# A change to a kernel

A Trainium2 kernel in Tile for eight cores. Each change is traced through the code before it is run; then its result is given, and at the end why.

## The inputs

From the reference program:

~~~python
D_MODEL = 1024
BATCH = 1
SEQ = 256
DEPTH = 1
GRID_W = 64
N_DIFF_HEADS = 4
DIFF_HEAD_DIM = 64
DIFF_V_DIM = 2 * DIFF_HEAD_DIM
ROPE_THETA = 500000.0
ROPE_DIM = DIFF_HEAD_DIM // 4
Q_BLOCK = 128
N_NA_HEADS = 8
NA_HEAD_DIM = 64
NA_KR_MAX = 8
NA_KC = 16
A_QK_W = N_DIFF_HEADS * 2 * DIFF_HEAD_DIM
A_V_W = N_DIFF_HEADS * DIFF_V_DIM
B_W = N_NA_HEADS * NA_HEAD_DIM
IN_W = 2 * A_QK_W + A_V_W + 3 * B_W + 2 * D_MODEL
PEER_HEADS = 8
PEER_N_KEYS = 128
PEER_N_EXPERTS = PEER_N_KEYS * PEER_N_KEYS
PEER_QUERY_DIM = 256
PEER_TOPK = 16
PEER_TOKEN_BLOCK = 128
EPS = 1e-6
kernel_name = "hybrid_diffattn_natten_peer_block"
_drawn_inputs = setup_float32
def setup_float32(seed: int = 0) -> dict:
    key = jax.random.key(0)
    ks = jax.random.split(key, 20)
    f32 = jnp.float32
    nrm = lambda k, shape, scale: jax.random.normal(k, shape, f32) * scale
    return {
        "x": nrm(ks[0], (BATCH, SEQ, D_MODEL), 1.0),
        "w_in": nrm(ks[1], (DEPTH, D_MODEL, IN_W), D_MODEL ** -0.5),
        "w_proj_a": nrm(ks[2], (DEPTH, A_V_W, D_MODEL), A_V_W ** -0.5),
        "w_proj_b": nrm(ks[3], (DEPTH, B_W, D_MODEL), B_W ** -0.5),
        "w_out": nrm(ks[4], (DEPTH, D_MODEL, D_MODEL), D_MODEL ** -0.5),
        "norm_mix": 1.0 + nrm(ks[5], (DEPTH, D_MODEL), 0.02),
        "norm_ffn": 1.0 + nrm(ks[6], (DEPTH, D_MODEL), 0.02),
        "norm_final": 1.0 + nrm(ks[7], (D_MODEL,), 0.02),
        "lambda_q1": nrm(ks[8], (DEPTH, DIFF_HEAD_DIM), 0.1),
        "lambda_k1": nrm(ks[9], (DEPTH, DIFF_HEAD_DIM), 0.1),
        "lambda_q2": nrm(ks[10], (DEPTH, DIFF_HEAD_DIM), 0.1),
        "lambda_k2": nrm(ks[11], (DEPTH, DIFF_HEAD_DIM), 0.1),
        "diff_subln": 1.0 + nrm(ks[12], (DEPTH, DIFF_V_DIM), 0.02),
        "na_rpb": nrm(ks[13], (DEPTH, N_NA_HEADS, 2 * NA_KR_MAX - 1, 2 * NA_KC - 1), 0.1),
        "peer_w_query": nrm(ks[14], (DEPTH, D_MODEL, PEER_HEADS * PEER_QUERY_DIM), D_MODEL ** -0.5),
        "peer_sub_keys": nrm(ks[15], (DEPTH, PEER_HEADS, 2, PEER_N_KEYS, PEER_QUERY_DIM // 2), (PEER_QUERY_DIM // 2) ** -0.5),
        "peer_u": nrm(ks[16], (DEPTH, PEER_N_EXPERTS, D_MODEL), D_MODEL ** -0.5),
        "peer_v": nrm(ks[17], (DEPTH, PEER_N_EXPERTS, D_MODEL), 0.5),
    }
def setup_float32(seed=0):
    import zlib
    import numpy as np
    out = dict(_drawn_inputs(seed))
    spreads = {}
    factors = {'norm_final': 2.866, 'lambda_k1': 4.413, 'lambda_q2': 4.713}
    for name, (base, spread) in spreads.items():
        noise = np.random.default_rng([zlib.crc32(name.encode()), seed]).standard_normal(out[name].shape)
        drawn = base * np.exp(spread * noise) if base else spread * noise
        out[name] = __import__('jax').numpy.asarray(drawn.astype(out[name].dtype))
    for name, factor in factors.items():
        out[name] = (out[name] * factor).astype(out[name].dtype)
    return out
def setup_inputs():
    return {k: jnp.asarray(v).astype(jnp.bfloat16) for k, v in setup_float32(0).items()}
~~~

## The kernel

This version passes the check below. Parts that the changes do not touch are left out, as marked.

~~~python
import ml_dtypes
import numpy as np
import concourse.bass as bass
from concourse import mybir
BF = mybir.dt.bfloat16
F16 = mybir.dt.float16
F32 = mybir.dt.float32
I32 = mybir.dt.int32
U32 = mybir.dt.uint32
ACT = mybir.ActivationFunctionType
ALU = mybir.AluOpType
AX = mybir.AxisListType
ENG = mybir.EngineType
EPS = 1e-6
NEG = -1.0e30
LOWEST = -3.0e38
PE_TURNED = ((3, 0), (3, 1), (6, 0), (6, 1))
def input_shard_spec():
    s = ("core_a", "core_b", "hbm")
    return {"peer_u": (None, s, None), "peer_v": (None, s, None), "w_proj_b": (None, None, s)}
def _rope_tables():
    inv = 500000.0 ** (-np.arange(0, 16, 2, dtype=np.float64) / 16.0)
    tok = np.concatenate([np.arange(0, 256, 2), np.arange(1, 256, 2)])
    ang = tok[None, :].astype(np.float64) * inv[:, None]
    c = np.concatenate([np.cos(ang)] * 2).astype(np.float32)
    s = np.concatenate([np.sin(ang)] * 2).astype(np.float32)
    return np.stack([np.concatenate([-0.125 * c[:, h * 128:h * 128 + 128], c, -0.125 * s[:, h * 128:h * 128 + 128], s], axis=1)
                     for h in range(2)])
def _consts():
    p = np.arange(128)
    ident = np.eye(128)
    rot = np.zeros((128, 128))
    for m in (0, 64):
        for i in range(8):
            rot[m + 8 + i, m + i] = -1.0
            rot[m + i, m + 8 + i] = 1.0
    selo = np.zeros((128, 2, 32))
    for o in range(2):
        selo[p, o, o * 16 + p % 16] = 1.0
    perm = np.zeros((128, 32))
    perm[np.arange(32), np.arange(32) % 2 * 16 + np.arange(32) // 2] = 1.0
    hm128 = np.repeat((p[:, None] // 16 == np.arange(8)[None]).astype(float), 16, axis=1)
    sel16 = (p[:, None] % 16 == np.arange(16)[None]).astype(float)
    iota = np.tile(np.arange(128.0), (128, 1))
    psel = np.zeros((128, 2, 32))
    keep = np.zeros((128, 2, 32))
    for r in range(64):
        c = 63 - r
        psel[r, c % 2, c // 2] = -1.0
        cs = min(max(c - 8, 0), 48)
        kc = np.arange(64)
        keep[r] = ((kc >= cs) & (kc < cs + 16)).astype(float).reshape(32, 2).T
    out = np.where(keep > 0, 0.0, NEG)
    first = [ident, rot, psel.reshape(128, 64), keep.reshape(128, 64), out.reshape(128, 64)]
    rest = [selo.reshape(128, 64), sel16, perm, hm128, iota]
    return [np.concatenate(a, axis=1).astype(ml_dtypes.bfloat16) for a in (first, rest)]
def kernel(tc, ins, outs):
    nc = tc.nc
    out = outs[0]
    pid = nc.partition_id()
    head = pid // 2
    par = pid % 2
    groups = [list(range(8))]
    c1, c2 = _consts()
    cst_d = nc.inline_tensor(c1, name="k_consts")
    cst2_d = nc.inline_tensor(c2, name="k_consts2")
    rope_d = nc.inline_tensor(_rope_tables(), name="k_rope")
    blk_d = nc.inline_tensor(np.tile(np.eye(16, dtype=np.float32), (8, 8)), name="k_blk")
    with tc.tile_pool(name="big", bufs=1) as bigp, tc.tile_pool(name="e", bufs=1) as ep, \
         tc.tile_pool(name="a", bufs=1) as ap, \
         tc.psum_pool(name="ps", bufs=4) as pp, tc.psum_pool(name="pt", bufs=3) as pt, \
         tc.psum_pool(name="ph", bufs=1) as ph, \
         tc.tile_pool(name="dr", bufs=1, space=bass.MemoryType.DRAM) as dp, \
         nc.allow_low_precision("bf16 matmul operands"), \
         nc.allow_non_contiguous_dma("weight slices"), \
         tc.manual_schedule(engines={ENG.PE, ENG.DVE, ENG.Activation, ENG.Pool, ENG.SP}):
        V, S, G = nc.vector, nc.scalar, nc.gpsimd
        def T(shape, dt=F32, name=None):
            return ap.tile(shape, dt, name=name)
        spot = {"early": 0, "late": 0}
        def _place(kind, shape, dt, name):
            size = int(np.prod(shape[1:])) * (2 if dt == BF else 4)
            at = spot[kind]
            spot[kind] += -(-size // 64) * 64
            return ep.tile(shape, dt, name=name, offset=at)
        def E(shape, dt=F32, name=None):
            return _place("early", shape, dt, name)
        def L(shape, dt=F32, name=None):
            size = int(np.prod(shape[1:])) * (2 if dt == BF else 4)
            at = spot["late"]
            spot["late"] += size
            assert spot["late"] <= 32768
            return bigp.tile(shape, dt, name=name, offset=at)
        def M(shape, dt, name, at):
            return ep.tile(shape, dt, name=name, offset=at)
        def PS(dt=F32, shape=None):
            return pp.tile(shape or [128, 512], dt, name="ps", tag="ps")
        def PT(dt=F32, shape=None):
            return pt.tile(shape or [128, 512], dt, name="pt", tag="pt")
# ... lines 100 to 106 left out
        prec = [T([128, 1024], BF, "prec0"), T([128, 896], BF, "prec1a"), T([128, 128], BF, "prec1b")]
        fin = [T([128, 1024], BF, f"fin{n}") for n in range(2)]
        rall = T([128, 1], F32, "rall")
        cc_cm = tc.collective(replica_groups=groups, sems=15+1,
                              shared_outs=[t[:] for t in (yall, yallb, mrec, *x2, rsall, rmsg, *grec[0], *grec[1], *prec, *fin, rall)])
        cc = cc_cm.__enter__()
        s_y, s_m, s_x0, s_x1, s_r, s_e0, s_g0, s_g0b, s_g1, s_g1b, s_p0, s_p1, s_p2, s_f0, s_f1, s_yb = cc.sems
        bulk_ = []
        def after(d, first):
            tc.add_manual_dep(d.ins, first.ins.name,
                              mybir.DependencyInfo(mybir.DependencyClass.Sync, mybir.DependencyReason.DATA),
                              reason="keep the queue short")
        def bulk(out, in_, depth=2, behind=None):
            outs_, ins_ = (out, in_) if isinstance(out, list) else ([out], [in_])
            ds = [nc.sync.dma_start(out=o, in_=i) for o, i in zip(outs_, ins_)]
            if len(bulk_) >= depth:
                after(ds[0], bulk_[-depth])
            if behind is not None:
                after(ds[0], behind)
            d = ds[-1]
            bulk_.append(d)
        tick = T([128, 8], F32, "tick")
        def sent(n):
            return G.memset(tick[:, n:n + 1], 0.0)
        V.memset(tick[:], 0.0)
        S.activation(out=tick[:, 7:8], in_=tick[:, 7:8], func=ACT.Exp)
        xd = ins["x"][0].rearrange("(x j) d -> j x d", j=2)
        xs = [E([128, 1024], BF, f"xs{t}") for t in range(2)]
        nc.sync.dma_start(out=xs[0][:], in_=xd[0])
        nc.sync.dma_start(out=xs[1][:], in_=xd[1])
        cb = T([128, 448], BF, "cb")
        S.dma_start(out=cb[:], in_=cst_d[:, :])
# ... lines 139 to 147 left out
        S.dma_start(out=gro[8:9, :], in_=ins["diff_subln"][0:1, :])
        S.dma_start(out=gffn[:], in_=ins["norm_ffn"][0, :].rearrange("(p c) -> p c", c=8))
# ... lines 150 to 158 left out
        wg = E([128, 8, 256], BF, "wg")
        nc.sync.dma_start(out=wk_a[:], in_=win[:, :, bass.ds(head * 128 + 512, 128)])
        nc.sync.dma_start(out=wq_a[:], in_=win[:, :, bass.ds(head * 128, 128)])
        rope = E([128, 768], F32, "rope")
        V.memset(rope[:, 0:128], -0.125)
        V.memset(rope[:, 128:384], 1.0)
        V.memset(rope[:, 384:768], 0.0)
        for m in (0, 64):
            nc.sync.dma_start(out=rope[m:m + 16, :], in_=rope_d[bass.ds(par, 1), :, :].rearrange("a p f -> (a p) f"))
        nbias = E([64, 7, 64], BF, "nbias")
        rpw = bass.AP(ins["na_rpb"][:].tensor, 76, [[465, 8], [1, 64], [31, 7], [1, 64]])
        nc.sync.dma_start(out=nbias[:], in_=rpw[bass.ds(pid, 1)].rearrange("a p r k -> (a p) r k"))
        nc.sync.dma_start(out=wqk_b[:, :, 0:64], in_=win[:, :, bass.ds(pid * 64 + 1536, 64)])
        nc.sync.dma_start(out=wqk_b[:, :, 64:128], in_=win[:, :, bass.ds(pid * 64 + 2048, 64)])
        nc.sync.dma_start(out=wv[:, :, 0:128], in_=win[:, :, bass.ds(head * 128 + 1024, 128)])
        nc.sync.dma_start(out=wv[:, :, 128:192], in_=win[:, :, bass.ds(pid * 64 + 2560, 64)])
        nc.sync.dma_start(out=wg[:, :, 0:128], in_=win[:, :, bass.ds(pid * 128 + 3072, 128)])
        nc.sync.dma_start(out=wg[:, :, 128:256], in_=win[:, :, bass.ds(pid * 128 + 4096, 128)])
        wpa = T([128, 4, 128], BF, "wpa")
        nc.sync.dma_start(out=wpa[:], in_=ins["w_proj_a"][0].rearrange("(c p) n -> p c n", p=128)[:, :, bass.ds(pid * 128, 128)])
        wpb = T([128, 4, 128], BF, "wpb")
        nc.sync.dma_start(out=wpb[:], in_=ins["w_proj_b"][0].rearrange("(p c) n -> p c n", c=4))
        wo = T([128, 1024], BF, "wo")
        nc.sync.dma_start(out=wo[:], in_=ins["w_out"][0, bass.ds(pid * 128, 128), :])
        nc.sync.dma_start(out=cb2[:], in_=cst2_d[:, :])
        wq = T([128, 8, 256], BF, "wq")
        skn = E([128, 2, 128], BF, "skn")
        nc.sync.dma_start(out=skn[:], in_=ins["peer_sub_keys"][0, bass.ds(pid, 1)].rearrange("h q (k b) d -> (h q k) b d", b=2))
        uts = [bigp.tile([128, 2, 4, 128, 2], BF, name=f"ut{n}", offset=32768 + n * 4096) for n in range(8)]
        vts = [M([128, 2, 1024], BF, f"vt{n}", n * 4096) for n in range(8)]
# ... lines 189 to 191 left out
        def load_u(n, behind=None, ks=(0, 1), depth=2):
            if ks[0] == 0:
                us[n] = bigp.tile([128, 2, 1024], BF, name=f"us{n}", offset=n * 4096)
            if (n, ks[0]) in PE_TURNED:
                bulk(us[n][:, ks[0]:ks[-1] + 1], ins["peer_u"][0].rearrange("(i j) d -> j i d", j=128)[:, n * 2 + ks[0]:n * 2 + ks[-1] + 1, :],
                     behind=behind, depth=depth)
                return
            bulk([us[n][a * 32:a * 32 + 32, ks[0]:ks[-1] + 1].rearrange("p k (b f) -> p (k b) f", b=4) for a in range(4)],
                 [bass.AP(ud, (n * 2 + ks[0]) * 131072 + a * 256, [[1024, 32], [32768, len(ks) * 4], [1, 256]]) for a in range(4)],
                 behind=behind, depth=depth)
        def load_v(n, behind=None):
            bulk(vts[n][:], vd[:, n * 2:n * 2 + 2, :], behind=behind)
        def turn_u(n, ks=(0, 1)):
            for k in ks:
                if (n, k) in PE_TURNED:
                    tp = PS(BF, [128, 8, 128])
                    for c in range(8):
                        nc.tensor.transpose(tp[:, c, :], us[n][:, k].rearrange("p (d c) -> p c d", c=8)[:, c], ident)
                    S.copy(out=uts[n][:, k].rearrange("p c e two -> p (c e two)"), in_=tp[:].rearrange("p c e -> p (c e)"))
                    continue
                V.transpose(out=uts[n][:, k].rearrange("p c e two -> p (c e two)").bitcast(U32).rearrange("p (c b j) -> p c b j", c=4, b=4),
                            in_=us[n][:, k].bitcast(U32).rearrange("p (b i c) -> p c b i", b=4, c=4))
# ... lines 214 to 217 left out
        hn = ph.tile([128, 512], F32, name="hn")
        def keep_warm(n):
            for _ in range(n):
                nc.tensor.matmul(hn[:], lhsT=warm[:, 0:128], rhs=warm[:], start=True, stop=True)
        keep_warm(9)
        halfn = T([128, 32], F32, "halfn")
        G.memset(halfn[:], -0.5)
# ... lines 225 to 227 left out
        S.activation(out=junk[:], in_=xs[0][:], func=ACT.Square, scale=1.0 / 32, accum_out=ssx[:, 0:1])
        V.scalar_tensor_tensor(out=junk2[:, 0:512], in0=xs[1][:, 0:512], scalar=1.0 / 1024, in1=xs[1][:, 0:512],
                               op0=ALU.mult, op1=ALU.mult, accum_out=ssx[:, 1:2])
        S.activation(out=junk2[:, 512:1024], in_=xs[1][:, 512:1024], func=ACT.Square, scale=1.0 / 32, accum_out=ssx[:, 2:3])
        rsx = T([128, 2], F32, "rsx")
        for t in range(2):
            if t == 0:
                G.tensor_scalar(out=rsx[:, 0:1], in0=ssx[:, 0:1], scalar1=EPS, scalar2=None, op0=ALU.add)
            else:
                V.tensor_scalar(out=rsx[:, 1:2], in0=ssx[:, 1:2], scalar1=ssx[:, 2:3], scalar2=EPS, op0=ALU.add, op1=ALU.add)
            G.tensor_tensor(out=rsx[:, t:t + 1], in0=rsx[:, t:t + 1], in1=halfn[:, 0:1], op=ALU.pow)
# ... lines 239 to 259 left out
        for t in range(2):
            V.tensor_scalar(out=xn[t][:], in0=xs[t][:], scalar1=rsx[:, t:t + 1], scalar2=None, op0=ALU.mult)
            if t == 1:
                gm = T([128, 9], F32, "gm")
# ... lines 264 to 267 left out
        for t in range(2):
            for c in range(8):
                nc.tensor.transpose(tps[c // 2][:, c % 2, t * 128:(t + 1) * 128], xn[t][:, c * 128:(c + 1) * 128], ident)
        keep_warm(4)
        for c4 in range(4):
            tp = tps[c4]
            if c4 % 2 == 0:
                V.tensor_tensor(out=xnT[:, c4 * 2:c4 * 2 + 2, :], in0=tp[:],
                                in1=gm32[:, c4 * 2:c4 * 2 + 2].unsqueeze(2).to_broadcast([128, 2, 256]), op=ALU.mult)
            else:
                for c in range(2):
                    S.activation(out=xnT[:, c4 * 2 + c, :], in_=tp[:, c, :], func=ACT.Copy,
# ... lines 280 to 292 left out
        S.copy(out=qkT[:, 128:384], in_=kps[:, 0:256])
        V.tensor_tensor(out=t1[:, 128:384], in0=kps[:, 0:256], in1=rope[:, 128:384], op=ALU.mult)
        krp, qrp = PS(), PS()
        nc.tensor.matmul(krp[:, 0:256], lhsT=rot, rhs=qkT[:, 128:384], start=True, stop=True)
        S.copy(out=qkT[:, 0:128], in_=qps[:, 0:128])
        nq = PT(F32, [64, 256])
        nk = PT(F32, [64, 256])
        def na_proj(dst, h, cs):
            for c in cs:
                nc.tensor.matmul(dst[:], lhsT=wqk_b[:, c, h * 64:(h + 1) * 64], rhs=xnT[:, c, :],
                                 start=c == 0, stop=c == 7)
# ... lines 304 to 308 left out
        V.tensor_tensor(out=t2[:, 128:384], in0=krp[:, 0:256], in1=rope[:, 512:768], op=ALU.mult)
        V.tensor_tensor(out=t1[:, 0:128], in0=qps[:, 0:128], in1=rope[:, 0:128], op=ALU.mult)
        V.tensor_tensor(out=t2[:, 0:128], in0=qrp[:, 0:128], in1=rope[:, 384:512], op=ALU.mult)
        V.tensor_tensor(out=qkr[:], in0=t1[:], in1=t2[:], op=ALU.add)
        nqT = E([64, 256], BF, "nqT")
        S.mul(out=nqT[:], in_=nq[:], mul=-0.125)
# ... lines 315 to 323 left out
        V.tensor_reduce(out=mnd[:, 0:1], in_=sd[0][:, 0:256], axis=AX.X, op=ALU.min)
        V.tensor_reduce(out=mnd[:, 1:2], in_=sd[1][:, 0:256], axis=AX.X, op=ALU.min)
# ... lines 326 to 329 left out
        V.tensor_copy(out=nkT[:], in_=nk[:])
        V.tensor_reduce(out=ls[:], in_=prod[:], axis=AX.X, op=ALU.add)
        S.activation(out=ls[:], in_=ls[:], func=ACT.Exp)
# ... lines 333 to 340 left out
        def v_proj(t, cs=range(8)):
            for c in cs:
                nc.tensor.matmul(vps[t][:, 0:192], lhsT=xnT[:, c, t * 128:(t + 1) * 128],
                                 rhs=wv[:, c, :], start=c == 0, stop=c == 7)
# ... lines 345 to 350 left out
        V.reciprocal(out=rzd[:], in_=zd[:])
        for j in range(2):
            V.tensor_reduce(out=mnn[:, j:j + 1], in_=sn[:, j * 256:(j + 1) * 256], axis=AX.X, op=ALU.min)
        V.scalar_tensor_tensor(out=neglam[:], in0=ls[:, 1:2], scalar=-0.2, in1=ls[:, 0:1], op0=ALU.add, op1=ALU.subtract)
        cmix = T([128, 1], F32, "cmix")
        V.scalar_tensor_tensor(out=cmix[:], in0=zd[:, 0:1], scalar=neglam[:], in1=rzd[:, 1:2],
                               op0=ALU.mult, op1=ALU.mult)
        V.tensor_scalar(out=ed[:, 1, :], in0=ed[:, 1, :], scalar1=cmix[:], scalar2=None, op0=ALU.mult)
        edS = E([128, 2, 2, 128], BF, "edS")
        def turn_d(m):
            edT = PT(BF, [128, 2, 128])
            for t in range(2):
                nc.tensor.transpose(edT[:, t, :], ed[:, m, t * 128:(t + 1) * 128], ident)
            V.tensor_copy(out=edS[:, m], in_=edT[:])
# ... lines 365 to 380 left out
        V.tensor_copy(out=enS[:], in_=enT[:])
# ... lines 382 to 390 left out
        V.reciprocal(out=rzn[:], in_=zn[:])
        sso = T([128, 1], F32, "sso")
        S.activation(out=junk[:, 0:128], in_=op_[:, 0:128], func=ACT.Square, scale=rzd[:, 0:1], accum_out=sso[:])
        G.tensor_scalar(out=sso[:], in0=sso[:], scalar1=1.0 / 128, scalar2=EPS, op0=ALU.mult, op1=ALU.add)
        G.tensor_tensor(out=sso[:], in0=sso[:], in1=halfn[:, 0:1], op=ALU.pow)
        V.scalar_tensor_tensor(out=y[:, 128:256].rearrange("p (a b) -> p a b", a=2),
                               in0=opn[:, 0:128].rearrange("p (a b) -> p a b", a=2), scalar=0.5,
                               in1=rzn[:].unsqueeze(2).to_broadcast([128, 2, 64]), op0=ALU.mult, op1=ALU.mult)
        rz4 = T([128, 1], F32, "rz4")
        V.tensor_scalar(out=rz4[:], in0=rzd[:, 0:1], scalar1=0.4, scalar2=None, op0=ALU.mult)
        gps = PT()
        def gate(g, cs):
            for c in cs:
                nc.tensor.matmul(gps[:, g * 256:(g + 1) * 256], lhsT=wg[:, c, g * 128:(g + 1) * 128], rhs=xnT[:, c, :],
                                 start=c == 0, stop=c == 7)
# ... lines 406 to 410 left out
        V.tensor_copy(out=ymb[:], in_=yPb[:])
# ... lines 412 to 417 left out
        V.tensor_scalar(out=y[:, 0:128], in0=op_[:, 0:128], scalar1=sso[:], scalar2=rz4[:], op0=ALU.mult, op1=ALU.mult)
        yP = PS(BF, [128, 128])
        nc.tensor.transpose(yP[:], y[:, 0:128], ident)
        ym = T([128, 128], BF, "ym")
        S.activation(out=ym[:], in_=yP[:], func=ACT.Copy, scale=gm[:, 8:9])
        inc = cc.remote_dma_broadcast_einops(yall[:], ym[:], remote_sem=s_y, repeat="R p f -> S p R f")
        cc.wait_inc(s_y, inc, acquire=[yall[:]])
        gate(1, range(8))
        tg = T([128, 2, 256], F32, "tg")
        S.activation(out=tg[:], in_=gps[:].rearrange("p (a b) -> p a b", a=2), func=ACT.Tanh, scale=0.5)
        y_sent = sent(0)
        load_u(0, y_sent)
        load_u(1)
        xz = T([128, 2, 1024], BF, "xz")
        G.memset(xz[:], 0.0)
        for j in range(2):
            G.tensor_copy(out=xz[:, j, bass.ds(pid * 128, 128)], in_=xs[j][:, bass.ds(pid * 128, 128)])
        G.tensor_copy(out=iotaR[:], in_=iota.unsqueeze(2).to_broadcast([128, 128, 16]))
        kT = T([128, 2, 128], BF, "kT")
        kp = PS(BF, [128, 2, 128])
        for k in range(2):
            nc.tensor.transpose(kp[:, k, :], skn[:, k, :], ident)
        V.tensor_copy(out=kT[:].rearrange("p q (k b) -> p b q k", b=2), in_=kp[:].rearrange("p b (q k) -> p b q k", q=2))
        wqT = M([128, 2, 1024], BF, "wqT", 24576)
        comb = M([128, 8, 256], F16, "comb", 28672)
        def turn_wq(b, copy):
            tp = PT(BF, [128, 2, 4, 128])
            for p in range(2):
                for c in range(4):
                    nc.tensor.transpose(tp[:, p, c, :], wq[:, b * 4 + c, p * 128:(p + 1) * 128], ident)
            if copy is None:
                return tp
            copy(out=wqT[:, :, b * 512:(b + 1) * 512], in_=tp[:].rearrange("p q c d -> p q (c d)"))
        def combine(c2, copy):
            cp = PS(F32, [128, 2, 2, 128])
            for c in range(2):
                for p in range(2):
                    r = (c2 * 2 + c) * 128
                    nc.tensor.matmul(cp[:, c, p, :], lhsT=wqT[:, p, r:r + 128], rhs=kT[:, p, :], start=True, stop=True)
            copy(out=comb[:, c2 * 2:c2 * 2 + 2, :], in_=cp[:].rearrange("p c q k -> p c (q k)"))
        turn_wq(0, S.copy)
        mT = T([128, 256], BF, "mT")
        msend = T([128, 2, 1024], BF, "msend")
        for j in range(2):
            pj = PS()
            for hd in range(4):
                nc.tensor.matmul(pj[:, 0:128], lhsT=wpa[:, hd, :], rhs=yall[:, 2 * hd + j, :],
                                 start=hd == 0, stop=hd == 3)
            for c in range(4):
                nc.tensor.matmul(pj[:, 128:256], lhsT=wpb[:, c, :], rhs=yallb[:, c, j * 128:(j + 1) * 128],
                                 start=c == 0, stop=c == 3)
            mg = T([128, 2, 128], F32, f"mg{j}")
            V.scalar_tensor_tensor(out=mg[:], in0=tg[:, :, j * 128:(j + 1) * 128], scalar=1.0,
                                   in1=pj[:, 0:256].rearrange("p (a b) -> p a b", a=2), op0=ALU.add, op1=ALU.mult)
            V.tensor_tensor(out=mT[:, j * 128:(j + 1) * 128], in0=mg[:, 0, :], in1=mg[:, 1, :], op=ALU.add)
        wq1 = turn_wq(1, None)
        m_inc = 0
        for j in range(2):
            for d in range(2):
                mp = PS()
                nc.tensor.matmul(mp[:], lhsT=mT[:, j * 128:(j + 1) * 128], rhs=wo[:, d * 512:(d + 1) * 512],
                                 start=True, stop=True)
                mo = msend[:, j].rearrange("p (c e) -> p e c", c=8)[:, d * 64:(d + 1) * 64]
                mi = mp[:].rearrange("p (e c) -> p e c", c=8)
                if d == 0:
                    S.copy(out=mo, in_=mi)
                elif j == 0:
                    V.tensor_copy(out=mo, in_=mi)
                else:
                    V.tensor_copy(out=mo[:, 0:32], in_=mi[:, 0:32])
                    S.copy(out=mo[:, 32:64], in_=mi[:, 32:64])
            m_inc += cc.remote_dma_broadcast_einops(mrec[:, j * 1024:(j + 1) * 1024], msend[:, j, :], remote_sem=s_m,
                                                    rearrange="R (S i) f -> S (R i) f")
        cc.wait_inc(s_m, m_inc, acquire=[mrec[:]])
        m_sent = sent(1)
        load_u(2, m_sent)
        S.copy(out=wqT[:, :, 512:1024], in_=wq1[:].rearrange("p q c d -> p q (c d)"))
        turn_u(0)
        rxP = PS(F32, [128, 64])
        for j in range(2):
            nc.tensor.matmul(rxP[:, 0:32], lhsT=rsx[:, j:j + 1].to_broadcast([128, 128]), rhs=sel[:, j], start=j == 0, stop=j == 1)
        for j in range(2):
            nc.tensor.matmul(rxP[0:32, 32:33], lhsT=sel[:, j], rhs=rsx[:, j:j + 1], start=j == 0, stop=j == 1)
        grs = T([128, 8, 32], F32, "grs")
        V.tensor_tensor(out=grs[:], in0=gffn.unsqueeze(2).to_broadcast([128, 8, 32]),
                        in1=rxP[:, 0:32].unsqueeze(1).to_broadcast([128, 8, 32]), op=ALU.mult)
        rx2 = T([32, 1], F32, "rx2")
        V.tensor_copy(out=rx2[:], in_=rxP[0:32, 32:33])
        V.tensor_tensor(out=rx2[:], in0=rx2[:], in1=rx2[:], op=ALU.mult)
        turn_u(1, (0,))
        hp = PS(F32, [128, 8, 32])
        for c in range(8):
            for j in range(2):
                nc.tensor.matmul(hp[:, c, j * 16:(j + 1) * 16], lhsT=xs[j][:].rearrange("p (d c) -> p c d", c=8)[:, c],
                                 rhs=cb[:, bass.ds(pid * 16, 16)], start=c == 0 and j == 0, stop=False,
                                 skip_group_check=True)
        keep_warm(3)
        for c in range(8):
            for j in range(2):
                nc.tensor.matmul(hp[:, c, j * 16:(j + 1) * 16], lhsT=mrec[:, j * 1024 + c * 128:j * 1024 + (c + 1) * 128],
                                 rhs=sel16, start=False, stop=c == 7 and j == 1, skip_group_check=True)
        xh = T([128, 8, 32], F16, "xh")
        for n in range(2):
            V.tensor_tensor(out=xh[:, n * 4:n * 4 + 4], in0=hp[:, n * 4:n * 4 + 4], in1=grs[:, n * 4:n * 4 + 4], op=ALU.mult)
            sem = (s_x0, s_x1)[n]
            inc = cc.remote_dma_broadcast_einops(x2[n][:], xh[:, n * 4:n * 4 + 4].rearrange("p c t -> p (c t)"),
                                                 remote_sem=sem, repeat="R p f -> S p R f")
            cc.wait_inc(sem, inc, acquire=[x2[n][:]])
        turn_u(1, (1,))
        sq = T([128, 8, 32], BF, "sq")
        S.activation(out=sq[:], in_=hp[:], func=ACT.Square, scale=1.0 / 32)
        combine(0, S.copy)
        combine(1, S.copy)
        ssP = PS(F32, [128, 64])
        for c in range(8):
            nc.tensor.matmul(ssP[0:32, 32:33], lhsT=sq[:, c, :], rhs=onesb[:, 0:1], start=c == 0, stop=c == 7)
        rsh = T([32, 1], F32, "rsh")
        V.tensor_scalar(out=rsh[:], in0=ssP[0:32, 32:33], scalar1=EPS, scalar2=rx2[:], op0=ALU.add, op1=ALU.mult)
        G.tensor_tensor(out=rsh[:], in0=rsh[:], in1=halfn[0:32, 0:1], op=ALU.pow)
        combine(2, V.tensor_copy)
        combine(3, S.copy)
        keep_warm(2)
        rsP = ssP[:, 0:32]
        nc.tensor.matmul(rsP, lhsT=rsh[:].to_broadcast([32, 128]), rhs=idf[:], start=True, stop=True)
        x2r = M([128, 8, 2, 128], F16, "x2r", 40960)
        def regroup(n):
            V.tensor_copy(out=x2r[:, n * 4:n * 4 + 4].rearrange("p c h (r t) -> p r (c h) t", r=8),
                          in_=x2[n][:].rearrange("p r (c t) -> p r c t", c=8))
        regroup(0)
        rsb = T([128, 2, 16], F16, "rsb")
        V.tensor_copy(out=rsb[:].rearrange("p j i -> p (j i)"), in_=rsP)
        inc = cc.remote_dma_broadcast_einops(rsall[:], rsb[:], remote_sem=s_r, repeat="R p j i -> S p j R i")
        cc.wait_inc(s_r, inc, acquire=[rsall[:]])
        regroup(1)
        x_sent = sent(2)
        for n in range(3, 8):
            load_u(n, x_sent if n == 3 else None)
        load_v(0)
        mx = T([128, 2048], F32, "mx")
        for k in range(4):
            j, e = k // 2, k % 2 * 64
            G.tensor_tensor(out=mx[:, k * 512:(k + 1) * 512].rearrange("p (e c) -> p e c", c=8),
                            in0=msend[:, j].rearrange("p (c e) -> p e c", c=8)[:, e:e + 64],
                            in1=xz[:, j].rearrange("p (e c) -> p e c", c=8)[:, e:e + 64], op=ALU.add)
        aa = M([128, 16, 2, 128], BF, "aa", 32768)
        ups = {}
        def turned(n, k, c):
            if (n, k) in PE_TURNED:
                return uts[n][:, k].rearrange("p c e two -> p (c e two)")[:, c * 128:(c + 1) * 128]
            return uts[n][:, k, c // 2, :, c % 2]
        def expert_u(n, ks=(0, 1), cs=(0, 8)):
            if ks[0] == 0 and cs[0] == 0:
                ups[n] = PT()
            for k in ks:
                for c in range(*cs):
                    nc.tensor.matmul(ups[n][:, k * 256:(k + 1) * 256], lhsT=turned(n, k, c),
                                     rhs=x2s[:, c], start=c == 0, stop=c == 7)
        turn_u(2, (0,))
        x2s = M([128, 8, 256], F16, "x2s", 45056)
        for c in range(0, 8, 2):
            V.tensor_tensor(out=x2s[:, c:c + 2], in0=x2r[:, c:c + 2].rearrange("p c h t -> p c (h t)"),
                            in1=rsall[:].rearrange("p j r i -> p (j r i)").unsqueeze(1).to_broadcast([128, 2, 256]), op=ALU.mult)
        turn_u(2, (1,))
        ssb = []
        scs = [PS(F32, [128, 256]) for _ in range(2)]
        for b in range(2):
            for hf in range(2):
                for c in range(b * 4, b * 4 + 4):
                    nc.tensor.matmul(scs[hf][:], lhsT=x2r[:, c, hf, :], rhs=comb[:, c, :], start=c == 0, stop=c == 7)
        rtP = PS(F32, [128, 2])
        for hf in range(2):
            nc.tensor.matmul(rtP[:, hf:hf + 1], lhsT=rsall[0:1, hf].rearrange("p r i -> p (r i)"), rhs=one16[:], start=True, stop=True)
        rt = T([128, 2], F32, "rt")
        V.tensor_copy(out=rt[:], in_=rtP[:])
        for hf in range(2):
            sb = T([128, 2, 128], F32, f"ssb{hf}")
            S.copy(out=sb[:], in_=scs[hf][:].rearrange("p (q k) -> p q k", q=2))
            ssb.append(sb)
        v16 = T([128, 2, 2, 16], F32, "v16")
        i16 = T([128, 2, 2, 16], U32, "i16")
        if_ = T([128, 2, 2, 16], F32, "if_")
        ct = T([128, 2, 78], F32, "ct")
        ex = T([128, 2, 78], F32, "ex")
        ci = T([128, 2, 62], F32, "ci")
        cw = T([128, 2, 62], F32, "cw")
        kk = T([128, 2, 62], F32, "kk")
        kw = T([128, 2, 62], F32, "kw")
        k16 = T([128, 2, 16], F32, "k16")
        zr = T([128, 2], F32, "zr")
        nm = T([128, 2], F32, "nm")
        kx = T([128, 2, 3, 16], I32, "kx")
        jb = T([128, 2, 3, 16], BF, "jb")
        ojs, ois = [], []
        wks_ = [[T([128, 128], F32, f"wk{hf}{p}") for p in range(2)] for hf in range(2)]
        def select(hf):
            v, wks, sb = v16[:, hf], wks_[hf], ssb[hf]
            for p in range(2):
                V.max(out=v[:, p, 0:8], in_=sb[:, p, :])
            for p in range(2):
                V.match_replace(out=wks[p][:], in_to_replace=v[:, p, 0:8], in_values=sb[:, p, :], imm_value=LOWEST)
            for p in range(2):
                V.max(out=v[:, p, 8:16], in_=wks[p][:])
        def outer(eng, dst, src):
            for o, a0, na, nb_ in ((0, 0, 2, 16), (32, 2, 2, 5), (42, 4, 4, 3), (54, 8, 8, 1)):
                eng.tensor_tensor(out=dst[:, :, o:o + na * nb_].rearrange("p h (a b) -> p h a b", a=na),
                                  in0=src[:, :, 0, a0:a0 + na].unsqueeze(3).to_broadcast([128, 2, na, nb_]),
                                  in1=src[:, :, 1, 0:nb_].unsqueeze(2).to_broadcast([128, 2, na, nb_]), op=ALU.add)
        def top16(dst, src, work, low):
            for hf in range(2):
                V.max(out=dst[:, hf, 0:8], in_=src[:, hf, :])
            for hf in range(2):
                V.match_replace(out=work[:, hf, :], in_to_replace=dst[:, hf, 0:8], in_values=src[:, hf, :], imm_value=low)
            for hf in range(2):
                V.max(out=dst[:, hf, 8:16], in_=work[:, hf, :])
        def candidates():
            cd = ct[:, :, 0:62]
            outer(V, cd, v16)
            V.scalar_tensor_tensor(out=nm[:], in0=cd[:, :, 0], scalar=-1.0, in1=rt[:], op0=ALU.mult, op1=ALU.mult)
            top16(ct[:, :, 62:78], cd, cw, LOWEST)
            for hf in range(2):
                S.activation(out=ex[:, hf, :], in_=ct[:, hf, :], func=ACT.Exp, scale=rt[:, hf:hf + 1], bias=nm[:, hf:hf + 1])
        def indices():
            for hf in range(2):
                for p in range(2):
                    V.max_index(out=i16[:, hf, p, 0:8], in_max=v16[:, hf, p, 0:8], in_values=ssb[hf][:, p, :])
                for p in range(2):
                    V.max_index(out=i16[:, hf, p, 8:16], in_max=v16[:, hf, p, 8:16], in_values=wks_[hf][p][:])
            G.tensor_scalar(out=if_[:, :, 0, :], in0=i16[:, :, 0, :], scalar1=131072.0, scalar2=1.0, op0=ALU.mult, op1=ALU.add)
            G.tensor_scalar(out=if_[:, :, 1, :], in0=i16[:, :, 1, :], scalar1=1024.0, scalar2=None, op0=ALU.mult)
            outer(G, ci, if_)
        def pick():
            V.tensor_reduce(out=zr[:], in_=ex[:, :, 62:78], axis=AX.X, op=ALU.add)
            kt = T([128, 2, 62], F32, "kt")
            V.scalar_tensor_tensor(out=kt[:], in0=ex[:, :, 0:62], scalar=1022.0, in1=ci[:], op0=ALU.mult, op1=ALU.add)
            V.reciprocal(out=zr[:], in_=zr[:])
            for hf in range(2):
                V.scalar_tensor_tensor(out=kk[:, hf], in0=ct[:, hf, 0:62], scalar=ct[:, hf, 77:78], in1=kt[:, hf],
# ... lines 655 to 657 left out
            V.tensor_copy(out=ki[:], in_=k16[:])
            V.tensor_scalar(out=zr[:], in0=zr[:], scalar1=1.0 / 1022, scalar2=None, op0=ALU.mult)
            V.tensor_scalar(out=kx[:, :, 2, :], in0=ki[:], scalar1=1023, scalar2=None, op0=ALU.bitwise_and)
            V.tensor_scalar(out=kx[:, :, 0, :], in0=ki[:], scalar1=17, scalar2=None, op0=ALU.logical_shift_right)
            V.tensor_scalar(out=kx[:, :, 1, :], in0=ki[:], scalar1=10, scalar2=127, op0=ALU.logical_shift_right,
                            op1=ALU.bitwise_and)
# ... lines 664 to 671 left out
        def expand():
            ze = T([128, 6, 8, 16], BF, "ze")
            V.tensor_tensor(out=ze[:], in0=rmsg[:].rearrange("p (a b) -> p a b", a=6).unsqueeze(2).to_broadcast([128, 6, 8, 16]),
                            in1=hm128.rearrange("p (a b) -> p a b", a=8).unsqueeze(1).to_broadcast([128, 6, 8, 16]),
                            op=ALU.mult)
            turn_u(5, (1,))
            zp = PS(F32, [128, 6, 16])
            for q in range(6):
                nc.tensor.matmul(zp[:, q, :], lhsT=ze[:, q].rearrange("p a b -> p (a b)"), rhs=sel16, start=True, stop=True)
            V.tensor_copy(out=jb[:].rearrange("p h a b -> p (h a) b"), in_=zp[:])
        def onehots(hf, t0, t1):
            if t0 == 0:
                ojs.append(L([128, 128, 16], BF, f"oj{hf}"))
                ois.append(L([128, 128, 16], BF, f"oi{hf}"))
            oj, oi, n = ojs[hf][:, :, t0:t1], ois[hf][:, :, t0:t1], t1 - t0
            for dst, q in ((oj, 1), (oi, 0)):
                V.tensor_tensor(out=dst, in0=iotaR[:, :, t0:t1],
                                in1=jb[:, hf, q, t0:t1].unsqueeze(1).to_broadcast([128, 128, n]), op=ALU.is_equal)
            for t in range(0, n, 4):
                V.tensor_tensor(out=oi[:, :, t:t + 4], in0=oi[:, :, t:t + 4],
                                in1=jb[:, hf, 2, t0 + t:t0 + t + 4].unsqueeze(1).to_broadcast([128, 128, 4]), op=ALU.mult)
        gss = []
        def gates(hf, t4s):
            if t4s[0] == 0:
                gss.append(L([128, 8, 16, 16], BF, f"gs{hf}"))
            gs = gss[hf]
            for t4 in t4s:
                gp = PS(F32, [128, 4, 128])
                for tt in range(4):
                    t = t4 * 4 + tt
                    nc.tensor.matmul(gp[:, tt, :], lhsT=ojs[hf][:, :, t], rhs=ois[hf][:, :, t], start=True, stop=True)
                S.copy(out=gs[:, :, :, t4 * 4:t4 * 4 + 4].rearrange("p s i t -> p t (s i)"), in_=gp[:])
        def send_gates(hf):
            for n in range(2):
                sem = (s_g0, s_g0b, s_g1, s_g1b)[hf * 2 + n]
                inc = cc.remote_dma_broadcast_einops(grec[hf][n][:], gss[hf][:, :, n * 8:n * 8 + 8].rearrange("p s i t -> p s (i t)"),
                                                     remote_sem=sem, rearrange="R P S F -> S P R F")
                cc.wait_inc(sem, inc, acquire=[grec[hf][n][:]])
        def gelu(n):
            S.activation(out=aa[:, n * 2:n * 2 + 2].rearrange("p a h b -> p (a h b)"), in_=ups[n][:], func=ACT.Gelu)
        gas = []
        def weigh(hf, i4s):
            if i4s[0] == 0:
                gas.append(L([128, 16, 128], BF, f"ga{hf}"))
            ga = gas[hf]
            for i4 in i4s:
                V.tensor_tensor(out=ga[:, i4 * 4:i4 * 4 + 4].rearrange("p i (r t) -> p i r t", r=8),
                                in0=aa[:, i4 * 4:i4 * 4 + 4, hf].rearrange("p i (r t) -> p i r t", r=8),
                                in1=grec[hf][i4 // 2][:, :, i4 % 2 * 64:i4 % 2 * 64 + 64].rearrange("p r (i t) -> p i r t", i=4),
                                op=ALU.mult)
        part = M([128, 2, 1024], BF, "part", 40960)
        accs = {}
        def expert_v(hf, c0, w, i0, i1):
            if i0 == 0:
                accs[hf, c0] = PT() if hf == 0 else PS()
            for i in range(i0, i1):
                nc.tensor.matmul(accs[hf, c0][:, 0:w], lhsT=gas[hf][:, i, :], rhs=vts[i // 2][:, i % 2, c0:c0 + w],
                                 start=i == 0, stop=i == 15)
        def evac_part(hf, c0, w):
            V.tensor_tensor(out=part[:, hf, c0:c0 + w], in0=accs[hf, c0][:, 0:w],
                            in1=mx[:, hf * 1024 + c0:hf * 1024 + c0 + w], op=ALU.add)
        def send_part(n):
            src = (part[:, 0, :], part[:, 1, 0:896], part[:, 1, 896:1024])[n]
            sem = (s_p0, s_p1, s_p2)[n]
            inc = cc.remote_dma_broadcast_einops(prec[n][:], src, remote_sem=sem, rearrange="R (S i) f -> S (R i) f")
            cc.wait_inc(sem, inc, acquire=[prec[n][:]])
        hns = [hn[:, 0:128], hn[:, 128:256]]
        def total(hf, n, q0, q1):
            for q in range(q0, q1):
                o = q % 2
                nc.tensor.matmul(hns[hf][q // 2 * 32:q // 2 * 32 + 32], lhsT=selo[:, o * 32:(o + 1) * 32],
                                 rhs=prec[n][:, (q - q0) * 128:(q - q0 + 1) * 128], start=hf == 0 and o == 0,
                                 stop=o == 1, skip_group_check=True, tile_position=(0, q // 2 * 32))
        ssf = T([128, 2], F32, "ssf")
        rsf = T([128, 2], F32, "rsf")
        fj = M([128, 2, 128], BF, "fj", 49152)
        fo_ = [M([128, 128], BF, f"fout{n}", 45056 + n * 256) for n in range(2)]
        ssqs = {}
        def norm_1(hf):
            S.activation(out=fj[:, hf], in_=hns[hf], func=ACT.Square, scale=1.0 / 32, accum_out=ssf[:, hf:hf + 1])
        def norm_2(hf):
            ssq = PT(F32, [128, 1])
            nc.tensor.matmul(ssq[:], lhsT=blk[:], rhs=ssf[:, hf:hf + 1], start=True, stop=True)
            ssqs[hf] = ssq
        def norm_3(hf):
            r = rsf[:, hf:hf + 1]
            V.tensor_scalar(out=r, in0=ssqs[hf][:], scalar1=EPS, scalar2=None, op0=ALU.add)
            G.tensor_tensor(out=r, in0=r, in1=halfn[:, 0:1], op=ALU.pow)
        def gather_out(hf):
            return cc.remote_dma_broadcast_einops(
                fin[hf][:], fo_[hf][:].rearrange_multi_partition("(q i) f -> q i f", q=8),
                remote_sem=(s_f0, s_f1)[hf], repeat="R q i f -> S (R i) (q f)")
        def finish_0():
            norm_3(0)
            V.scalar_tensor_tensor(out=fo_[0][:], in0=hns[0], scalar=rsf[:, 0:1], in1=gfin[:], op0=ALU.mult, op1=ALU.mult)
            cc.wait_inc(s_f0, gather_out(0), acquire=[fin[0][:]])
        fins = M([128, 1024], BF, "fins", 0)
        def finish_1():
            norm_1(1)
            V.tensor_tensor(out=fo_[1][:], in0=hns[1], in1=gfin[:], op=ALU.mult)
            inc = gather_out(1)
            norm_2(1)
            norm_3(1)
            inc += cc.remote_dma_broadcast_einops(rall[:], rsf[0:16, 1:2], remote_sem=s_f1, repeat="R i o -> S (R i) o")
            cc.wait_inc(s_f1, inc, acquire=[fin[1][:], rall[:]])
            V.tensor_scalar(out=fins[:], in0=fin[1][:], scalar1=rall[:], scalar2=None, op0=ALU.mult)
        ov = out[0].rearrange("(p j) d -> j p d", j=2)
        def store(hf, behind=None):
            d = nc.sync.dma_start(out=ov[hf], in_=(fin[0], fins)[hf][:])
            if behind is not None:
                after(d, behind)
        select(0)
        select(1)
        expert_u(0)
        turn_u(3)
        candidates()
        indices()
        expert_u(1)
        gelu(0)
        gelu(1)
        turn_u(4)
        pick()
        e_sent = sent(3)
        load_v(1, e_sent)
        load_v(2)
        load_v(3)
        load_v(4)
        expert_u(2)
        gelu(2)
        turn_u(6)
        expert_u(3)
        gelu(3)
        turn_u(5, (0,))
        expert_u(4, (0,))
        expand()
        expert_u(4, (1,))
        gelu(4)
        onehots(0, 0, 8)
        expert_u(5)
        gelu(5)
        expert_u(6, (0,))
        gates(0, (0, 1))
        onehots(0, 8, 16)
        gates(0, (2, 3))
        expert_u(6, (1,))
        send_gates(0)
        gelu(6)
        g_sent = sent(4)
        load_v(5, g_sent)
        load_v(6)
        load_v(7)
        blk = T([128, 128], F32, "blk")
        nc.sync.dma_start(out=blk[:], in_=blk_d[:, :])
        gfin = T([128, 128], BF, "gfin")
        nc.sync.dma_start(out=gfin[:], in_=bass.AP(ins["norm_final"][:].tensor, 0, [[128, 8], [0, 16], [1, 128]]))
        turn_u(7)
        expert_u(7)
        gelu(7)
        onehots(1, 0, 8)
        gates(1, (0, 1))
        weigh(0, (0, 1))
        weigh(0, (2, 3))
        onehots(1, 8, 16)
        expert_v(0, 0, 512, 0, 8)
        expert_v(0, 512, 512, 0, 8)
        gates(1, (2, 3))
        send_gates(1)
        expert_v(0, 0, 512, 8, 16)
        expert_v(0, 512, 512, 8, 16)
        weigh(1, (0,))
        evac_part(0, 0, 512)
        weigh(1, (1, 2))
        evac_part(0, 512, 512)
        weigh(1, (3,))
        send_part(0)
        expert_v(1, 0, 512, 0, 16)
        total(0, 0, 0, 8)
        norm_1(0)
        expert_v(1, 512, 384, 0, 4)
        norm_2(0)
        evac_part(1, 0, 512)
        finish_0()
        expert_v(1, 512, 384, 4, 16)
        evac_part(1, 512, 384)
        send_part(1)
        expert_v(1, 896, 128, 0, 16)
        total(1, 1, 0, 7)
        evac_part(1, 896, 128)
        send_part(2)
        store(0, sent(5))
        total(1, 2, 7, 8)
        finish_1()
        cc_cm.__exit__(None, None, None)
        store(1)
~~~

## The check

Each version is built for the chip and then run in the instruction-level simulator with its race detector on. The run must end, and the outputs must be finite and agree with the reference within bounds. A version can fail by a data race, a semaphore race, a deadlock, NaN or inf, wrong values, a read of memory that it has not written, or a refusal by the build. The simulator fills memory that was never written with NaN and refuses most reads of bytes that still belong to an earlier tile. Tile gives a tile its slot at its first write; tiles of one tag take their slots in the order in which the code first writes them, while other ready work may be reordered; a deadlock over slots is found when the kernel is built.

## Change 1, to the kernel above

~~~diff
--- before.py
+++ after.py
@@ -14,7 +14,7 @@
 EPS = 1e-6
 NEG = -1.0e30
 LOWEST = -3.0e38
-PE_TURNED = ((3, 0), (3, 1), (6, 0), (6, 1))
+PE_TURNED = ((2, 0), (3, 0), (3, 1), (6, 0))
 def input_shard_spec():
     s = ("core_a", "core_b", "hbm")
     return {"peer_u": (None, s, None), "peer_v": (None, s, None), "w_proj_b": (None, None, s)}
@@ -490,7 +490,8 @@
                                                     rearrange="R (S i) f -> S (R i) f")
         cc.wait_inc(s_m, m_inc, acquire=[mrec[:]])
         m_sent = sent(1)
-        load_u(2, m_sent)
+        load_u(2, m_sent, (0,))
+        load_u(2, None, (1,), 3)
         S.copy(out=wqT[:, :, 512:1024], in_=wq1[:].rearrange("p q c d -> p q (c d)"))
         turn_u(0)
         rxP = PS(F32, [128, 64])
@@ -536,7 +537,7 @@
         G.tensor_tensor(out=rsh[:], in0=rsh[:], in1=halfn[0:32, 0:1], op=ALU.pow)
         combine(2, V.tensor_copy)
         combine(3, S.copy)
-        keep_warm(2)
+        turn_u(2, (0,))
         rsP = ssP[:, 0:32]
         nc.tensor.matmul(rsP, lhsT=rsh[:].to_broadcast([32, 128]), rhs=idf[:], start=True, stop=True)
         x2r = M([128, 8, 2, 128], F16, "x2r", 40960)
@@ -551,7 +552,8 @@
         regroup(1)
         x_sent = sent(2)
         for n in range(3, 8):
-            load_u(n, x_sent if n == 3 else None)
+            for ks in ((0,), (1,)) if n == 6 else ((0, 1),):
+                load_u(n, x_sent if n == 3 else None, ks)
         load_v(0)
         mx = T([128, 2048], F32, "mx")
         for k in range(4):
@@ -572,12 +574,11 @@
                 for c in range(*cs):
                     nc.tensor.matmul(ups[n][:, k * 256:(k + 1) * 256], lhsT=turned(n, k, c),
                                      rhs=x2s[:, c], start=c == 0, stop=c == 7)
-        turn_u(2, (0,))
+        turn_u(2, (1,))
         x2s = M([128, 8, 256], F16, "x2s", 45056)
         for c in range(0, 8, 2):
             V.tensor_tensor(out=x2s[:, c:c + 2], in0=x2r[:, c:c + 2].rearrange("p c h t -> p c (h t)"),
                             in1=rsall[:].rearrange("p j r i -> p (j r i)").unsqueeze(1).to_broadcast([128, 2, 256]), op=ALU.mult)
-        turn_u(2, (1,))
         ssb = []
         scs = [PS(F32, [128, 256]) for _ in range(2)]
         for b in range(2):
@@ -765,7 +766,8 @@
             norm_3(0)
             V.scalar_tensor_tensor(out=fo_[0][:], in0=hns[0], scalar=rsf[:, 0:1], in1=gfin[:], op0=ALU.mult, op1=ALU.mult)
             cc.wait_inc(s_f0, gather_out(0), acquire=[fin[0][:]])
-        fins = M([128, 1024], BF, "fins", 0)
+        ov = out[0].rearrange("(p j) d -> j p d", j=2)
+        fins = [M([128, 512], BF, f"fins{n}", n * 1024) for n in range(2)]
         def finish_1():
             norm_1(1)
             V.tensor_tensor(out=fo_[1][:], in0=hns[1], in1=gfin[:], op=ALU.mult)
@@ -774,12 +776,12 @@
             norm_3(1)
             inc += cc.remote_dma_broadcast_einops(rall[:], rsf[0:16, 1:2], remote_sem=s_f1, repeat="R i o -> S (R i) o")
             cc.wait_inc(s_f1, inc, acquire=[fin[1][:], rall[:]])
-            V.tensor_scalar(out=fins[:], in0=fin[1][:], scalar1=rall[:], scalar2=None, op0=ALU.mult)
-        ov = out[0].rearrange("(p j) d -> j p d", j=2)
-        def store(hf, behind=None):
-            d = nc.sync.dma_start(out=ov[hf], in_=(fin[0], fins)[hf][:])
-            if behind is not None:
-                after(d, behind)
+            for n in range(2):
+                c = slice(n * 512, n * 512 + 512)
+                V.tensor_scalar(out=fins[n][:], in0=fin[1][:, c], scalar1=rall[:], scalar2=None, op0=ALU.mult)
+                (nc.sync, S)[n].dma_start(out=ov[1][:, c], in_=fins[n][:])
+        def store_0(behind):
+            after(nc.sync.dma_start(out=ov[0], in_=fin[0][:]), behind)
         select(0)
         select(1)
         expert_u(0)
@@ -798,7 +800,7 @@
         load_v(4)
         expert_u(2)
         gelu(2)
-        turn_u(6)
+        turn_u(6, (0,))
         expert_u(3)
         gelu(3)
         turn_u(5, (0,))
@@ -824,6 +826,7 @@
         nc.sync.dma_start(out=blk[:], in_=blk_d[:, :])
         gfin = T([128, 128], BF, "gfin")
         nc.sync.dma_start(out=gfin[:], in_=bass.AP(ins["norm_final"][:].tensor, 0, [[128, 8], [0, 16], [1, 128]]))
+        turn_u(6, (1,))
         turn_u(7)
         expert_u(7)
         gelu(7)
@@ -858,8 +861,7 @@
         total(1, 1, 0, 7)
         evac_part(1, 896, 128)
         send_part(2)
-        store(0, sent(5))
+        store_0(sent(5))
         total(1, 2, 7, 8)
         finish_1()
         cc_cm.__exit__(None, None, None)
-        store(1)
~~~

### Trace

**Step 1. The hunks in order.**
- `PE_TURNED` becomes `((2, 0), (3, 0), (3, 1), (6, 0))`. Half (2,0) moves to TensorE plus ScalarE, and half (6,1) moves to VectorE. Touched: `us[2]`, `us[6]`, `uts[2]`, `uts[6]`, tag `ps`.
- `load_u(2, m_sent)` splits into two bulk loads, the second with depth 3.
- `keep_warm(2)` before `rsP` is replaced by `turn_u(2, (0,))`, which takes one `ps` tile.
- The load loop splits n == 6 into `(0,)` and `(1,)`.
- `turn_u(2, (0,))` before `x2s` becomes `turn_u(2, (1,))`, and the later `turn_u(2, (1,))` is removed.
- `fins` becomes two [128, 512] tiles at bytes 0 and 1024 of pool `e`. `ov` moves up.
- `finish_1` scales and stores by halves, on the sync and scalar queues. `store` becomes `store_0`.
- `turn_u(6)` becomes `turn_u(6, (0,))`.
- `turn_u(6, (1,))` is added after the `gfin` load, before `turn_u(7)`.
- `store_0(sent(5))` replaces `store(0, ...)`, and the final `store(1)` is removed.

**Step 2. Do the split loads match how each half is turned?**
`load_u(2, m_sent, (0,))` allocates `us[2]` because `ks[0] == 0`. (2,0) is in the table, so it loads `us[2][:, 0:1]` from rows `[:, 4:5, :]`. `load_u(2, None, (1,), 3)` skips the allocation. (2,1) is not in the table, so four DMAs fill 32 partitions each of `us[2][.., 1:2]`, at offset `(4 + 1) * 131072 + a * 256`, with counts 32, 4 and 256. That is 1024 elements per partition, which is the size of the half.

For n = 6, (6,0) loads the plain form from index 12, and (6,1) loads the blocked form from `13 * 131072`. For n = 3 both halves are in the table and one plain load covers indices 6 and 7. Formats agree with `turn_u` and with `turned` for every split half.

**Step 3. Queue throttling.**
At the second load of n = 2, `bulk_` ends in [u0, u1, u2a], so depth 3 selects `bulk_[-3]`, u0. The first load of n = 2 with depth 2 also selected u0. At n = 3, `bulk_[-2]` is u2a. Every edge points to an earlier load, so these edges form no cycle.

**Step 4. Can the earlier `turn_u(2, (0,))` starve tag `ps`, which has 4 slots?**
The tile is [128, 8, 128] bf16, or 2048 bytes per partition: one bank. The last `ps` tiles in writing order are `rxP`, `hp`, cp0, cp1, `ssP`, cp2, cp3, then this `tp`.

`rxP` is finished by `grs` and `rx2`, written earlier. `hp` is finished by `xh` and `sq`. cp0 and cp1 are finished by `combine(0, S.copy)` and `combine(1, S.copy)`. At `tp`, `ssP`, cp2 and cp3 may still be held, which leaves one slot, freed by ScalarE copies that do not depend on `tp`. `ssP` is written again by the `rsP` matmul behind the transposes on TensorE, but `tp` does not need the slot of `ssP`.

The transposes wait for the u2a load, which waits on `m_sent` and u0. Both come earlier and neither needs `rsP`. No slot cycle follows.

**Step 5. Is the transpose into `tp` legal?**
Input and output are both bf16, and each innermost run of the output is 128 elements of unit step. The Trainium skill's PSUM page says a transpose of 2-byte elements writes pairs as one word, and that each lands at its own address when runs are even and word-aligned. Both hold here. The ScalarE copy reads PSUM and writes SBUF, which that engine may do.

**Step 6. Both halves of n = 2 before their use.**
`turn_u(2, (0,))` and `turn_u(2, (1,))` are both written before `x2s`. The first reader is `expert_u(2)`, called after `pick()`. Producers precede the reader in the code.

**Step 7. Both halves of n = 6 before their use?**
The calls after the change, in order:
- `turn_u(6, (0,))` after `gelu(2)`. It runs the loop once with k = 0 and writes only `uts[6][:, 0]`.
- `expert_u(6, (0,))` after `gelu(5)`. It reads `uts[6][:, 0]`, which is written.
- `gates(0, (0, 1))`, `onehots(0, 8, 16)`, `gates(0, (2, 3))`.
- `expert_u(6, (1,))`.
- `send_gates(0)`, `gelu(6)`, the loads of `vts` 5 to 7, `blk` and `gfin`.
- `turn_u(6, (1,))`.

So is `uts[6][:, 1]` written before `expert_u(6, (1,))`? With k = 1, `turned(6, 1, c)` finds (6,1) outside the table and returns `uts[6][:, 1, c // 2, :, c % 2]`. For c = 0 this is block 0, lane 0; for c = 4 it is block 2, lane 0; for c = 7 it is block 3, lane 1. All eight matmuls take their stationary operand from that half.

The only writer of that half is the `V.transpose` in `turn_u(6, (1,))`, which stands after these matmuls and after `gelu(6)`. The other printed turns name n = 0, 1, 2, 3, 4, 5 and 7. Before the change `turn_u(6)` wrote both halves early, so the unprinted lines had no need to write this one.

Tile takes dependencies from the accesses in the order traced. The matmul therefore has no producer to wait for, and the later transpose is ordered behind it as a write after a read. It cannot be moved ahead of the read.

**Step 8. What is in those bytes?**
`uts[6]` lies in pool `big` at 32768 + 6 * 4096 = 57344, and half 1 covers bytes 59392 to 61440. The `us` tiles end at 32768, `L` asserts `spot["late"] <= 32768`, and the other `uts` tiles have their own 4096 bytes. No printed line writes that range earlier, so it holds the simulator's NaN fill. If the read were let through, `ups[6][:, 256:512]` would become NaN and `gelu(6)` would carry it into `aa`, `part` and the outputs.

**Step 9. Does the late turn also hit `us[6]` after reuse?**
`us[6]` is at 24576. The `L` tiles run in order: `oj0` 0, `oi0` 4096, `gs0` 8192, `oj1` 12288, `oi1` 16384, `gs1` 20480, `ga0` 24576. `ga0` is first written by `weigh(0, (0, 1))`, after `turn_u(6, (1,))`. The source bytes are still intact there.

**Step 10. The tail.**
`fins[0]` and `fins[1]` occupy bytes 0 to 2048 of pool `e`, over `vt0`. The last reads of `vt0` are in `expert_v(1, 896, 128, 0, 16)`, before `finish_1`. Each half is written by VectorE and then stored from the same tile, to disjoint columns of `ov[1]`. `ov` is defined before both users, and `store_0` receives the instruction that `sent(5)` returns. These stores close.

**Step 11. Forecast.**
The loads, the `ps` slots and the split store hold up. The fault is step 7: `expert_u(6, (1,))` reads a half of `uts[6]` whose only writer comes later. It is met on every schedule. The forecast is a read of never-written memory; the NaN that such a read would spread is the second-ranked form of the same fault.

Verdict before the run: it reads memory that it has not written, or goes out of bounds (chance of passing: 3 in 100).

### Result

The version read memory that it had not written, or went out of bounds.

~~~text
concourse.bass_interp.WorkerFailure: Worker process crashed during simulation: 1 (exit code 1), 2 (exit code 1), 3 (exit code 1), 4 (exit code 1), 5 (exit code 1), 6 (exit code 1), 7 (exit code 1), 8 (exit code 1)
Worker 1 raised RuntimeError: Attempt to read data for sbuf tensor ut6_199 (id: 49) accessed memory that's uninitialized
(The other workers' errors are in this exception's `raised`, and on stderr.)
~~~

## Trying a fix

Step 7 found this fault. The message's `ut6_199` is the tile `ut6`, that is `uts[6]`; `expert_u(6, (1,))` reads its half 1 before `turn_u(6, (1,))` writes it. The repair must put that turn ahead of those matmuls, keeping VectorE for (6,1).

~~~diff
--- before.py
+++ after.py
@@ -816,4 +816,5 @@
         onehots(0, 8, 16)
         gates(0, (2, 3))
+        turn_u(6, (1,))
         expert_u(6, (1,))
         send_gates(0)
@@ -827,5 +828,4 @@
         gfin = T([128, 128], BF, "gfin")
         nc.sync.dma_start(out=gfin[:], in_=bass.AP(ins["norm_final"][:].tensor, 0, [[128, 8], [0, 16], [1, 128]]))
-        turn_u(6, (1,))
         turn_u(7)
         expert_u(7)
~~~

The transpose now precedes its eight readers in the code, so they wait for it. It takes no PSUM slot, and `us[6]` stays intact because `ga0` is first written later. The load of (6,1) waits only on earlier loads and `x_sent`, so no cycle is expected. The remaining risk is a second fault in the split loads, the early turn of (2,0) or the split tail, which the first run did not necessarily reach. Chance of passing: 90 in 100.

The patched version passed the check.

The run confirms that with `turn_u(6, (1,))` ahead of `expert_u(6, (1,))` every read has a producer and that the rest of change 1 passes beside it; the patched version was not run on a chip. The patch cures the fault. It gives up the placing of the (6,1) turn behind `gelu(6)`. Another place, not tried, is beside `turn_u(6, (0,))`, where the earlier kernel turned both halves.

## Why change 1 failed

Dependencies are taken from accesses in the order the code makes them, so of the writes to what it reads, a reader waits only for those that stand before it. The check supplies the rest: memory that was never written may not be read as the stationary operand of these matmuls. Before the change, `turn_u(6)` stood before `expert_u(3)` and wrote both halves in time.

A chip would be harmed (not run): from the code, these matmuls would multiply whatever SBUF held there, and `gelu(6)` would carry it towards the outputs.

The trace in hindsight. Step 8's address range recounts correctly, as do step 9's `L` offsets at 4096 bytes per tile. Steps 7 and 8 are the deciding steps for the fault, and they hold.

The message settles step 8's doubt: the simulator refuses the read, so no NaN spreads. Step 7 leaned partly on left-out lines when it inferred that nothing unprinted writes the half; the result bears it out. The patched version keeps the split loads, the earlier `turn_u(2, (0,))` and the halved `fins` stores, so steps 2 to 6 and 10 closed rightly as far as the check goes.

To carry over. When a call that writes a buffer, or a part split off from it, is moved later, list in code order every reader that needs what it writes and confirm that the moved call still stands before the first one.
